# A change to a kernel

A Trainium2 kernel in Tile for eight cores. Each change is traced through the code before it is run; then its result is given, and at the end why.

## The inputs

From the reference program:

~~~python
D_MODEL = 1024
BATCH = 1
SEQ = 512
DEPTH = 2
CHUNK = 64
D_FF = 2816
SSD_WIDTH = D_MODEL // 2
SSD_HEAD_DIM = 64
SSD_HEADS = SSD_WIDTH // SSD_HEAD_DIM
SSD_GROUPS = 2
SSD_STATE = 64
SSD_CONV = 4
SSD_CONV_DIM = SSD_WIDTH + 2 * SSD_GROUPS * SSD_STATE
HG_WIDTH = D_MODEL - SSD_WIDTH
HG_HEADS = 8
HG_VAL_HEAD = HG_WIDTH // HG_HEADS
HG_KEY_HEAD = 64
HG_KEY_DIM = HG_HEADS * HG_KEY_HEAD
HG_CHUNK = 16
D_MIX = SSD_WIDTH + HG_WIDTH
D_PROJ = SSD_WIDTH + SSD_CONV_DIM + SSD_HEADS + 2 * HG_KEY_DIM + 2 * HG_WIDTH
NORM_EPS = 1e-6
kernel_name = "hymba_ssd_hgrn2_macaron_trunk"
_drawn_inputs = setup_float32
def setup_float32(seed: int = 0) -> dict:
    key = jax.random.key(0)
    ks = jax.random.split(key, 24)
    f32 = jnp.float32
    def nrm(k, shape, fan_in):
        return jax.random.normal(k, shape, f32) * (fan_in ** -0.5)
    def gain(k, shape):
        return 1.0 + 0.05 * jax.random.normal(k, shape, f32)
    u = jax.random.uniform(ks[11], (DEPTH, SSD_HEADS), f32)
    dt0 = jnp.exp(u * (jnp.log(0.1) - jnp.log(0.001)) + jnp.log(0.001))
    dt_bias = dt0 + jnp.log(-jnp.expm1(-dt0))
    return {
        "x": jax.random.normal(ks[0], (BATCH, SEQ, D_MODEL), f32),
        "ffn1_norm": gain(ks[1], (DEPTH, D_MODEL)),
        "ffn1_w_gate": nrm(ks[2], (DEPTH, D_MODEL, D_FF), D_MODEL),
        "ffn1_w_up": nrm(ks[3], (DEPTH, D_MODEL, D_FF), D_MODEL),
        "ffn1_w_down": nrm(ks[4], (DEPTH, D_FF, D_MODEL), D_FF),
        "mix_norm": gain(ks[5], (DEPTH, D_MODEL)),
        "w_in": nrm(ks[6], (DEPTH, D_MODEL, D_PROJ), D_MODEL),
        "ssd_conv_w": nrm(ks[7], (DEPTH, SSD_CONV, SSD_CONV_DIM), SSD_CONV),
        "ssd_conv_b": 0.02 * jax.random.normal(ks[8], (DEPTH, SSD_CONV_DIM), f32),
        "ssd_dt_bias": dt_bias,
        "ssd_a_log": jnp.log(jax.random.uniform(ks[9], (DEPTH, SSD_HEADS), f32, 1.0, 16.0)),
        "ssd_d": gain(ks[10], (DEPTH, SSD_HEADS)),
        "ssd_norm_w": gain(ks[12], (DEPTH, SSD_WIDTH)),
        "hg_lb_logits": 0.5 * jax.random.normal(ks[13], (DEPTH, HG_KEY_DIM), f32),
        "hg_norm_w": gain(ks[14], (DEPTH, HG_VAL_HEAD)),
        "w_out": nrm(ks[15], (DEPTH, D_MIX, D_MODEL), D_MIX),
        "ffn2_norm": gain(ks[16], (DEPTH, D_MODEL)),
        "ffn2_w_gate": nrm(ks[17], (DEPTH, D_MODEL, D_FF), D_MODEL),
        "ffn2_w_up": nrm(ks[18], (DEPTH, D_MODEL, D_FF), D_MODEL),
        "ffn2_w_down": nrm(ks[19], (DEPTH, D_FF, D_MODEL), D_FF),
        "final_norm": gain(ks[20], (D_MODEL,)),
    }
def setup_float32(seed=0):
    import zlib
    import numpy as np
    out = dict(_drawn_inputs(seed))
    spreads = {}
    factors = {'ssd_conv_b': 2.851}
    for name, (base, spread) in spreads.items():
        noise = np.random.default_rng([zlib.crc32(name.encode()), seed]).standard_normal(out[name].shape)
        drawn = base * np.exp(spread * noise) if base else spread * noise
        out[name] = __import__('jax').numpy.asarray(drawn.astype(out[name].dtype))
    for name, factor in factors.items():
        out[name] = (out[name] * factor).astype(out[name].dtype)
    return out
def setup_inputs():
    return {k: jnp.asarray(v).astype(jnp.bfloat16) for k, v in setup_float32(0).items()}
~~~

## The kernel

This version passes the check below.

~~~python
import numpy as np
import ml_dtypes
import concourse.bass as bass
from concourse import mybir
BF = mybir.dt.bfloat16
F32 = mybir.dt.float32
ACTF = mybir.ActivationFunctionType
ALU = mybir.AluOpType
EPS = 1e-6
SHARD = ("core_a", "core_b", "hbm")
NH = 2
HT = 512 // NH
TS = HT // 8
NB = HT // 128
FT = [(0, 128), (128, 128), (256, 96)]
C_HALF, C_TRI, C_STR, C_NEG, C_M16, C_NORM, C_CHK, C_ROWB = (0, 128, 256, 384, 512, 640, 704, 712)
C_N = 840
R_TA, R_TB, R_LB, R_YN, R_N = 0, 8, 16, 18, 34
def input_shard_spec():
    return {
        "ffn1_w_gate": (None, None, SHARD),
        "ffn1_w_up": (None, None, SHARD),
        "ffn1_w_down": (None, SHARD, None),
        "ffn2_w_gate": (None, None, SHARD),
        "ffn2_w_up": (None, None, SHARD),
        "ffn2_w_down": (None, SHARD, None),
    }
def _consts():
    c = np.zeros((128, C_N), np.float32)
    i = np.arange(128)
    c[:, C_HALF:C_HALF + 128] = 0.5 * np.eye(128)
    c[:, C_TRI:C_TRI + 128] = i[:, None] <= i[None, :]
    c[:, C_STR:C_STR + 128] = i[:, None] > i[None, :]
    c[:, C_NEG:C_NEG + 128] = -29952.0 * (i[:, None] > i[None, :])
    c[:, C_M16:C_M16 + 128] = (i[:, None] <= i[None, :]) & (i[:, None] // 16 == i[None, :] // 16)
    c[:64, C_NORM:C_NORM + 64] = 1.0 / 64
    c[64:, C_NORM:C_NORM + 64] = 1.0 / 256
    c[:, C_CHK:C_CHK + 8] = i[:, None] // 16 == np.arange(8)[None, :]
    c[[R_TB + 3, R_TB + 7], C_ROWB + 64:C_ROWB + 128] = 1.0
    return c.astype(ml_dtypes.bfloat16)
BIAS = {"F": 0.0, "M": 150.0, "T": 400.0, "U": 400.0}
class Op:
    def __init__(self, eng, fn, reads, writes, dur, lag=130):
        keys = lambda aps: {(ap.tensor.name, q) for ap in aps for q in range(ap.start_partition() // 64, (ap.start_partition() + ap.shape[0] + 63) // 64)}
        self.eng, self.fn, self.dur, self.lag = eng, fn, dur, 200 if eng == "P" else lag
        self.reads, self.writes = keys(reads), keys(writes)
class Lazy:
    def __init__(self, eng, name):
        self._eng, self._name = eng, name
    def __getattr__(self, meth):
        real, name = getattr(self._eng, meth), self._name
        def make(*a, **k):
            aps = [x for x in list(a) + list(k.values()) if isinstance(x, bass.AP)]
            n = 1
            for d in aps[0].shape[1:]:
                n *= d
            wide = n
            for x in aps[1:]:
                if "scan" in meth:
                    wide = 2 * n
            if name == "P":
                dur = max(16, 0.51 * n) * (4 if aps[-1].dtype == F32 else 1)
            elif name == "A":
                dur = 60 + 0.85 * n
            elif name == "G":
                dur = 60 + (0.87 if meth in ("memset", "tensor_copy") else 2.2) * n
            else:
                dur = 67 + (0.52 if meth == "tensor_scalar" else 1.04) * wide
            return Op(name, lambda: real(*a, **k), aps[1:] + ([aps[0]] if meth == "copy_predicated" else []), aps[:1], dur)
        return make
def kernel(tc, ins, outs):
    nc = tc.nc
    out = outs[0]
    V, A, P, SP, G = nc.vector, nc.scalar, nc.tensor, nc.sync, nc.gpsimd
    act = A.activation
    mm = P.matmul
    pid = nc.partition_id()
    grp = pid // 4
    groups = [list(range(8))]
    with tc.sbuf_pool(name="w", bufs=1) as wp, tc.sbuf_pool(name="k", bufs=2) as kp, \
            tc.psum_pool(name="ps", bufs=1) as pp:
        cst = wp.tile([128, C_N], BF, name="cst")
        rows = wp.tile([56, 128], BF, name="rows")
        rowb = wp.tile([R_N, 128], BF, name="rowb")
        xrow = wp.tile([64, 1024], BF, name="xrow")
        scb = wp.tile([128, 3, 2], BF, name="scb")
        identt = wp.tile([128, 128], BF, name="identt")
        ones1kt = wp.tile([128, 128], BF, name="ones1kt")
        onest = wp.tile([128, 64], BF, name="onest")
        onesf = wp.tile([128, 128], F32, name="onesf")
        epsc = wp.tile([128, 1], F32, name="epsc")
        ident, ones1k = identt[:], ones1kt[:]
        A.preload_act_table_set("natural_log_exp_and_others")
        cdram = nc.inline_tensor(_consts(), name="cst_tab")
        for h in range(NH):
            SP.dma_start(out=xrow[h * TS:(h + 1) * TS, :], in_=ins["x"][0, bass.ds(pid * TS + h * HT, TS), :])
        for n, nm in enumerate(("ffn1_norm", "mix_norm", "ffn2_norm")):
            A.dma_start(out=rows[n * 16:n * 16 + 16, :], in_=ins[nm][:, :].rearrange("l (k p) -> (l k) p", p=128))
        A.dma_start(out=rows[48:56, :], in_=ins["final_norm"][:].rearrange("(k p) -> k p", p=128))
        G.memset(identt[:], 0.0)
        G.affine_select(out=identt[:], in_=identt[:], compare_op=ALU.not_equal, fill=1.0, base=0,
                        pattern=[[-1, 128]], channel_multiplier=1)
        V.memset(ones1kt[:], 1.0 / 1024)
        V.memset(epsc[:], EPS)
        V.memset(onesf[:], 1.0)
        V.memset(onest[:], 1.0)
        brow = wp.tile([1, 2, 2, 128], BF, name="brow")
        oner = wp.tile([1, HT], BF, name="oner")
        V.memset(brow[:], 0.0)
        V.memset(oner[:], 1.0)
        Wgu, Wd, Wm, Wo = {}, {}, {}, {}
        todo = []
        pace = wp.tile([1, 4], BF, name="pace")
        def load(dst, src):
            todo.append((dst, src))
        def flush(n, gate=None):
            for _ in range(min(n, len(todo))):
                dst, src = todo.pop(0)
                if gate is not None:
                    SP.dma_start(out=pace[:], in_=gate)
                SP.dma_start(out=dst, in_=src)
        def load_ffn(l, n):
            g = wp.tile([128, 8, 704], BF, name=f"wgu{l}{n}")
            d = wp.tile([128, 3, 1024], BF, name=f"wd{l}{n}")
            wg = [ins[f"ffn{n}_w_{nm}"][l].rearrange("(k p) f -> p k f", p=128) for nm in ("gate", "up")]
            for j in range(2):
                for k in range(0, 8, 4):
                    load(g[:, k:k + 4, j * 352:j * 352 + 352], wg[j][:, k:k + 4, :])
            wd = ins[f"ffn{n}_w_down"]
            for k in range(2):
                load(d[:, k, :], wd[l, k * 128:k * 128 + 128, :])
            load(d[0:96, 2, :], wd[l, 256:352, :])
            Wgu[l, n], Wd[l, n] = g, d
        def load_mix(l):
            m = wp.tile([128, 8, 513], BF, name=f"wm{l}")
            w = ins["w_in"][l].rearrange("(k p) f -> p k f", p=128)
            cols = [(0, grp * 64 + 1024), (64, pid * 64 + 512), (128, grp * 64 + 1152), (192, pid * 64),
                    (256, pid * 64 + 2312), (320, pid * 64 + 1800), (384, pid * 64 + 2824), (448, pid * 64 + 1288)]
            for dst, src in cols:
                load(m[:, :, dst:dst + 64], w[:, :, bass.ds(src, 64)])
            load(m[:, :, 512:513], w[:, :, bass.ds(pid + 1280, 1)])
            Wm[l] = m
        def load_out(l):
            o = wp.tile([128, 8, 1024], BF, name=f"wo{l}", tag="wo")
            wo = ins["w_out"]
            for i, p0 in enumerate((64, 0)):
                w = wo[l, i * 512:i * 512 + 512, :].rearrange("(c p) n -> p c n", p=64)
                for c in range(0, 8, 4):
                    load(o[p0:p0 + 64, c:c + 4, :], w[:, c:c + 4, :])
            Wo[l] = o
        load_ffn(0, 1)
        flush(4)
        SP.dma_start(out=cst[:], in_=cdram[:, :])
        SP.dma_start(out=rowb[:], in_=cdram[0:R_N, C_ROWB:C_ROWB + 128])
        cw, cb = ins["ssd_conv_w"], ins["ssd_conv_b"]
        cwr = lambda s: cw[:, :, s].rearrange("l k c -> (l k) c")
        sB, sX, sC = bass.ds(grp * 64 + 512, 64), bass.ds(pid * 64, 64), bass.ds(grp * 64 + 640, 64)
        SP.dma_start(out=rowb[R_TA:R_TA + 8, 0:64], in_=cwr(sB))
        SP.dma_start(out=rowb[R_TA:R_TA + 8, 64:128], in_=cwr(sX))
        SP.dma_start(out=rowb[R_TB:R_TB + 8, 0:64], in_=cwr(sC))
        SP.dma_start(out=rowb[R_LB:R_LB + 2, 64:128], in_=ins["hg_lb_logits"][:, bass.ds(pid * 64, 64)])
        SP.dma_start(out=rowb[R_YN:R_YN + 16, 64:128], in_=ins["ssd_norm_w"][:, :].rearrange("l (c p) -> (l c) p", p=64))
        for l in range(2):
            SP.dma_start(out=rowb[R_YN + 8 * l:R_YN + 8 * l + 8, 0:64], in_=ins["hg_norm_w"][l:l + 1, :].to_broadcast([8, 64]))
        SP.dma_start(out=brow[0:1, :, 0, 0:64], in_=cb[:, sB].unsqueeze(0))
        SP.dma_start(out=brow[0:1, :, 0, 64:128], in_=cb[:, sX].unsqueeze(0))
        SP.dma_start(out=brow[0:1, :, 1, 0:64], in_=cb[:, sC].unsqueeze(0))
        for n, nm in enumerate(("ssd_a_log", "ssd_dt_bias", "ssd_d")):
            for l in range(2):
                SP.dma_start(out=scb[:, n, l:l + 1], in_=ins[nm][l:l + 1, bass.ds(pid, 1)].to_broadcast([128, 1]))
        load_mix(0)
        load_out(0)
        load_ffn(0, 2)
        load_ffn(1, 1)
        load_mix(1)
        half = cst[:, C_HALF:C_HALF + 128]
        tri = cst[:, C_TRI:C_TRI + 128]
        strict = cst[:, C_STR:C_STR + 128]
        negm = cst[:, C_NEG:C_NEG + 128]
        m16 = cst[:, C_M16:C_M16 + 128].bitcast(mybir.dt.uint16)
        chk = cst[:, C_CHK:C_CHK + 8]
        PB = {"F": 2, "M": 2, "B": 1}
        def psA(name, dt=F32, tag="M"):
            return pp.tile([128, 2, 256], dt, name=name, tag=tag, bufs=PB[tag])
        def psS(shape, name, dt=F32):
            return pp.tile(shape, dt, name=name, tag="S", bufs=2)
        def psR(shape, name, dt=F32):
            return pp.tile(shape, dt, name=name, tag="R", bufs=1)
        hrecv = [wp.tile([128, 8, 8, TS], BF, name=f"hrecv{h}") for h in range(NH)]
        precv = [wp.tile([128, 8, 8, TS], BF, name=f"precv{h}") for h in range(NH)]
        yrecv = [wp.tile([128, 8, TS], BF, name=f"yrecv{h}") for h in range(NH)]
        frecv = [wp.tile([128, 8, 256], BF, name=f"frecv{h}") for h in range(NH)]
        xT = [wp.tile([128, 8, TS], F32, name=f"xT{h}") for h in range(NH)]
        raw = [wp.tile([128, 2, 3 + 512], BF, name=f"raw{l}") for l in range(2)]
        SM = [wp.tile([128, NB, 128], BF, name=f"sm{i}") for i in range(NH)]
        for t in raw:
            G.memset(t[:, :, 0:3], 0.0)
        for t in SM:
            G.memset(t[:], 0.0)
        import contextlib
        stk = contextlib.ExitStack()
        stk.enter_context(tc.manual_schedule())
        shared = [t[:] for t in hrecv + precv + yrecv + frecv]
        with tc.collective(replica_groups=groups, shared_outs=shared, sems=2 + 4 * 3 * NH) as cc:
            nsem = [0]
            def exch_now(dst, src, **kw):
                s = cc.sems[nsem[0]]
                nsem[0] += 1
                inc = cc.remote_dma_broadcast_einops(dst, src, remote_sem=s, **kw)
                cc.wait_inc(s, inc, acquire=[dst])
            xps = psA("xps", BF)
            xp = xps[:].rearrange("p a b -> p (a b)").rearrange("p (k t) -> p k t", k=8)
            for k in range(8):
                P.transpose(xp[:, k, :], xrow[:, k * 128:(k + 1) * 128], ident[0:64, 0:64])
            for h in range(NH):
                V.tensor_copy(xT[h][:], xp[:, :, h * TS:(h + 1) * TS])
            tabp = psS([128, 56], "tabp", BF)
            tab = wp.tile([128, 56], F32, name="tab")
            P.transpose(tabp[:], rows[:], ident[0:56, 0:56])
            V.tensor_copy(tab[:], tabp[:])
            V, A, P, G = (Lazy(e, n) for e, n in ((nc.vector, "V"), (nc.scalar, "A"), (nc.tensor, "P"), (nc.gpsimd, "G")))
            act, mm = A.activation, P.matmul
            def exch(dst, src, **kw):
                return Op("G", lambda: exch_now(dst, src, **kw), [src], [dst], 100, 1300 if "rearrange" in kw and dst.shape[1] * dst.shape[2] <= 256 else 3400)
            def run(gen):
                for op in gen:
                    op.fn()
            def rsqrt_ms(dst, src, n0, n1):
                yield act(dst, src, ACTF.Ln, bias=epsc[n0:n1, 0:1])
                yield act(dst, dst, ACTF.Exp, scale=-0.5)
            def norm(h, widx, last=False):
                sq = kp.tile([128, 8, TS], BF, name="sq")
                yield act(sq[:], xT[h][:], ACTF.Square)
                xw = kp.tile([128, 8, TS], F32, name="xw")
                yield G.tensor_tensor(xw[:], xT[h][:], tab[:, widx * 8:widx * 8 + 8].unsqueeze(2).to_broadcast([128, 8, TS]), ALU.mult)
                st = psR([128, TS], "st")
                for k in range(8):
                    yield mm(st[:], lhsT=ones1k, rhs=sq[:, k, :], start=(k == 0), stop=(k == 7))
                rs = kp.tile([128, TS], F32, name="rs")
                yield from rsqrt_ms(rs[:], st[:], 0, 128)
                hs = kp.tile([128, 8, TS], BF, name="hs")
                yield V.tensor_tensor(hs[:], xw[:], rs[:].unsqueeze(1).to_broadcast([128, 8, TS]), ALU.mult)
                if not last:
                    yield exch(hrecv[h][:], hs[:], repeat="R p k t -> S p R k t")
                    return
                fo = kp.tile([128, 256], BF, name="fo")
                fp = psR([128, 1, 256], "fp", BF)
                for q in range(4):
                    for j in range(2):
                        yield P.transpose(fp[32 * q:32 * q + 32, 0, j * 128:j * 128 + 128], hs[:, 2 * q + j, :], ident,
                                    tile_position=(0, 32 * q))
                yield V.tensor_copy(fo[:], fp[:, 0, :])
                yield exch(frecv[h][:], fo[:], repeat="R p f -> S p R f")
                for q in range(4):
                    SP.dma_start(out=out[0, h * HT:(h + 1) * HT, q * 256:q * 256 + 256].rearrange("(r p) f -> p r f", p=TS),
                                 in_=frecv[h][32 * q:32 * q + 32])
            run(norm(0, 0))
            flush(3)
            run(norm(1, 0))
            flush(2)
            tb = wp.tile([128, R_N], F32, name="tb")
            diag = wp.tile([128, 2, 2, 4, 128], BF, name="diag")
            scf = wp.tile([128, 3, 2], F32, name="scf")
            acol = wp.tile([128, 2], F32, name="acol")
            diagD = wp.tile([128, 2, 64], BF, name="diagD")
            lbw = wp.tile([128, 8], F32, name="lbw")
            w = lambda i, n=1: lbw[64:128, i:i + n]
            lbc, lnoml = w(4), w(6)
            def setup_pe():
                V, A, P = nc.vector, nc.scalar, nc.tensor
                tbp = psS([128, R_N], "tbp", BF)
                P.transpose(tbp[:], rowb[:], ident[0:R_N, 0:R_N])
                V.tensor_copy(tb[:], tbp[:])
                for l in range(2):
                    for j in range(2):
                        for k in range(4):
                            c = (R_TA, R_TB)[j] + 4 * l + k
                            V.tensor_scalar(diag[:, l, j, k, :], ident, tb[:, c:c + 1], None, ALU.mult)
            def setup_act():
                V, act = nc.vector, nc.scalar.activation
                V.tensor_copy(scf[:], scb[:])
                act(acol[:], scf[:, 0, :], ACTF.Exp)
                V.tensor_scalar(acol[:], acol[:], -1.0, None, ALU.mult)
                V.memset(diagD[:], 0.0)
                for l in range(2):
                    V.tensor_scalar(diagD[64:128, l, :], ident[64:128, 64:128], scf[64:128, 2, l:l + 1], None, ALU.mult)
                L0, L1 = tb[64:128, R_LB:R_LB + 1], tb[64:128, R_LB + 1:R_LB + 2]
                V.tensor_tensor(w(0), L0, L1, ALU.max)
                V.tensor_tensor(w(1), L0, w(0), ALU.subtract)
                V.tensor_tensor(w(2), L1, w(0), ALU.subtract)
                act(w(1, 2), w(1, 2), ACTF.Exp)
                V.tensor_tensor(w(3), w(1), w(2), ALU.add)
                V.reciprocal(w(3), w(3))
                V.tensor_tensor(w(4), w(2), w(3), ALU.mult)
                V.tensor_tensor(w(5), w(1), w(3), ALU.mult)
                act(w(6), w(5), ACTF.Ln)
            def ffn(l, n, h, tag):
                g, d = Wgu[l, n], Wd[l, n]
                hr = hrecv[h]
                a = kp.tile([128, 3, HT], BF, name=f"a{h}", bufs=1)
                npace = 2 if (l, n, h) == (0, 1, 0) else 1
                def glu(fi, ps):
                    M = FT[fi][1]
                    e = kp.tile([128, HT], F32, name=f"e{h}")
                    yield act(e[0:M], ps[0:M, 0, :], ACTF.Exp, scale=-1.0)
                    up = kp.tile([128, HT], BF, name=f"up{h}")
                    yield act(up[0:M], ps[0:M, 1, :], ACTF.Copy)
                    gs = kp.tile([128, HT], F32, name=f"gs{h}")
                    yield V.tensor_scalar(e[0:M], e[0:M], 1e18, None, ALU.min)
                    yield V.tensor_tensor(gs[0:M], up[0:M], ps[0:M, 0, :], ALU.mult)
                    yield act(e[0:M], e[0:M], ACTF.Ln, bias=1.0)
                    yield act(e[0:M], e[0:M], ACTF.Exp, scale=-1.0)
                    yield V.tensor_tensor(a[0:M, fi, :], gs[0:M], e[0:M], ALU.mult)
                    flush(npace, a[0:1, fi, 0:4])
                prev = None
                for fi, (f0, M) in enumerate(FT):
                    ps = psA("gu", tag=tag)
                    for j in range(2):
                        for k in range(8):
                            yield mm(ps[0:M, j, :], lhsT=g[:, k, j * 352 + f0:j * 352 + f0 + M], rhs=hr[:, :, k, :],
                               start=(k == 0), stop=(k == 7))
                        if j == 0 and fi > 0:
                            yield from glu(fi - 1, prev)
                        if j == 1 and fi == 2:
                            yield from glu(fi, ps)
                    prev = ps
                snd = kp.tile([128, 8, 8, TS], BF, name=f"snd{h}", bufs=1)
                dn = {}
                def down(q, fis):
                    if q not in dn:
                        dn[q] = psA("dn", tag=tag)
                    for j in range(2):
                        dc = 2 * q + j
                        for fi in fis:
                            M = FT[fi][1]
                            yield mm(dn[q][:, j, :], lhsT=d[0:M, fi, dc * 128:dc * 128 + 128], rhs=a[0:M, fi, :],
                               start=(fi == 0 and j == 0), stop=(fi == 2 and j == 1))
                def evac(q):
                    for j in range(2):
                        dst = snd[:, :, 2 * q + j, :]
                        src = dn[q][:, j, :].rearrange("p (s t) -> p s t", s=8)
                        if j == 0:
                            yield V.tensor_copy(dst, src)
                        else:
                            yield act(dst, src, ACTF.Copy)
                    flush(npace, snd[0:1, 0, 2 * q + 1, 0:4])
                yield from down(0, (0, 1))
                yield from down(1, (0, 1))
                yield from down(0, (2,))
                yield from evac(0)
                yield from down(1, (2,))
                yield from evac(1)
                yield from down(2, (0, 1, 2))
                yield from evac(2)
                yield from down(3, (0, 1, 2))
                yield from evac(3)
                yield exch(precv[h][:], snd[:], rearrange="R p S k t -> S p R k t")
            def ffn_tail(h, widx, last=False):
                ps = psR([128, 8, TS], "red")
                for r in range(8):
                    yield mm(ps[:], lhsT=half, rhs=precv[h][:, r, :, :], start=(r == 0), stop=(r == 7))
                yield V.tensor_tensor(xT[h][:], xT[h][:], ps[:], ALU.add)
                yield from norm(h, widx, last)
            SS32 = [wp.tile([64, 64], F32, name=f"ss32_{l}") for l in range(2)]
            HS32 = [wp.tile([128, 64], F32, name=f"hs32_{l}") for l in range(2)]
            def mix(l, h):
                m, hr = Wm[l], hrecv[h]
                W = lambda nm, dt=F32, fr=HT: kp.tile([128, fr], dt, name=nm, bufs=1)
                if (l, h) == (0, 0):
                    setup_act()
                def proj(ps, j, c0):
                    for k in range(8):
                        yield mm(ps[:, j, :], lhsT=m[:, k, c0 + j * 128:c0 + j * 128 + 128], rhs=hr[:, :, k, :],
                           start=(k == 0), stop=(k == 7))
                psb = psA("pb", tag="B")
                eb = kp.tile([128, 2, HT], F32, name="eb", bufs=1)
                ef, egq = eb[64:128, 0, :], eb[:, 1, :]
                f = psb[64:128, 0, :]
                KV = W("KV", BF)
                yield from proj(psb, 0, 256)
                yield act(ef, f, ACTF.Exp, scale=-1.0)
                yield V.tensor_scalar(ef, ef, 1e18, None, ALU.min)
                yield from proj(psb, 1, 256)
                l1T = W("l1T"); l1 = l1T[64:128]
                yield act(l1, ef, ACTF.Ln, bias=1.0)
                if l == 1:
                    l2T = W("l2T"); l2 = l2T[64:128]
                    yield act(l2, ef, ACTF.Ln, bias=1.0, scale=lbc)
                yield act(egq, psb[:, 1, :], ACTF.Exp, scale=-1.0)
                tT = W("tT"); t = tT[64:128]
                yield V.tensor_tensor(t, l1, f, ALU.add)
                psa = psA("pa")
                rw = raw[l]
                r0 = 3 + HT * h
                yield from proj(psa, 0, 0)
                yield V.tensor_scalar(egq, egq, 1e18, None, ALU.min)
                yield act(KV[0:64, :], psb[0:64, 0, :], ACTF.Copy)
                BT = W("BT"); B = BT[64:128]
                for b in range(NB):
                    s_ = slice(b * 128, b * 128 + 128)
                    if l == 0:
                        yield V.tensor_tensor_scan(B[:, s_], onesf[64:128, :], l1[:, s_], 0.0, ALU.mult, ALU.subtract)
                    else:
                        yield V.tensor_tensor_scan(B[:, s_], l2[:, s_], l1[:, s_], 0.0, ALU.add, ALU.subtract)
                yield act(egq, egq, ACTF.Ln, bias=1.0)
                yield act(rw[:, 0, r0:r0 + HT], psa[:, 0, :], ACTF.Copy)
                yield from proj(psa, 1, 0)
                yield act(rw[:, 1, r0:r0 + HT], psa[:, 1, :], ACTF.Copy)
                yield act(egq, egq, ACTF.Exp, scale=-1.0)
                Bc = B.rearrange("p (c i) -> p c i", i=16)
                B4 = B.rearrange("p (b c i) -> p b c i", c=8, i=16)
                bmT = W("bmT"); bm = bmT[64:128]
                yield V.tensor_tensor(bm.rearrange("p (c i) -> p c i", i=16), Bc,
                                Bc[:, :, 7:8].to_broadcast([64, HT // 16, 16]), ALU.subtract)
                RT = kp.tile([128, NB, 8], F32, name="RT"); R = RT[64:128]
                yield V.tensor_tensor(R[:, :, 0:7], B4[:, :, 1:8, 7], B4[:, :, 0:7, 7], ALU.subtract)
                yield V.tensor_tensor(R[:, :, 7], B4[:, :, 7, 15], B4[:, :, 7, 7], ALU.subtract)
                yield V.tensor_tensor(t, t, bm, ALU.add)
                psr = psS([1, HT], "psr")
                for k in range(8):
                    yield mm(psr[:], lhsT=m[:, k, 512:513], rhs=hr[:, :, k, :], start=(k == 0), stop=(k == 7))
                dtr = kp.tile([1, HT], F32, name="dtr", bufs=1)
                keT = W("keT", BF); ke = keT[64:128]
                yield act(ke, t, ACTF.Exp, scale=-1.0, **({"bias": lnoml} if l == 1 else {}))
                yield act(R, R, ACTF.Exp)
                yield act(dtr[:], psr[:], ACTF.Copy)
                yield V.tensor_tensor(KV[64:128, :].rearrange("p (c i) -> p c i", i=16),
                                ke.rearrange("p (c i) -> p c i", i=16),
                                R.rearrange("p b c -> p (b c)").unsqueeze(2).to_broadcast([64, HT // 16, 16]), ALU.mult)
                RR = kp.tile([128, NB, 64, 8], F32, name="RR", bufs=1)
                yield G.tensor_copy(RR[64:128], R.unsqueeze(2).to_broadcast([64, NB, 64, 8]))
                yield G.memset(RR[64:128, :, :, 0:1], 0.0)
                psc = psA("pc")
                for j in range(2):
                    yield mm(psc[:, j, :], lhsT=brow[0:1, l, j, :], rhs=oner[:], start=True, stop=False)
                    for k in range(4):
                        yield mm(psc[:, j, :], lhsT=diag[:, l, j, k, :], rhs=rw[:, j, r0 - 3 + k:r0 - 3 + k + HT],
                           start=False, stop=(k == 3))
                ec = kp.tile([128, 2, HT], F32, name="ec", bufs=1)
                e1T = W("e1T"); e1 = e1T[64:128]
                yield act(e1, bm, ACTF.Exp)
                yield act(ec[:], psc[:], ACTF.Exp, scale=-1.0)
                sgq = W("sgq", BF)
                yield V.tensor_tensor(sgq[:], egq, psb[:, 1, :], ALU.mult)
                q = sgq[64:128]
                qeT = W("qeT", BF); qe = qeT[64:128]
                yield V.tensor_tensor(qe, e1, q, ALU.mult)
                psd = psS([128, NB], "psd")
                for b in range(NB):
                    yield mm(psd[:, b:b + 1], lhsT=dtr[0:1, b * 128:b * 128 + 128], rhs=onesf[0:1, 0:1], start=True, stop=True)
                dts = kp.tile([128, 8, NB], F32, name="dts")
                D = lambda i: dts[:, i, :]
                yield V.tensor_scalar(D(0), psd[:], scf[:, 1, l:l + 1], None, ALU.add)
                tpk = psS([128, NB, 128], "tpk", BF)
                for b in range(NB):
                    yield P.transpose(tpk[:, b, :], KV[:, b * 128:b * 128 + 128], ident)
                vk = kp.tile([128, NB, 128], BF, name="vk", bufs=1)
                yield act(vk[:], tpk[:], ACTF.Copy)
                yield V.scalar_tensor_tensor(D(1), D(0), -1.0, D(0), ALU.mult, ALU.min)
                yield act(D(2), D(1), ACTF.Exp)
                yield act(D(2), D(2), ACTF.Ln, bias=1.0)
                yield V.tensor_scalar(ec[:], ec[:], 1e18, None, ALU.min)
                Ve = kp.tile([128, NB, 64, 8], BF, name="Ve", bufs=1)
                for b in range(NB):
                    yield (V if b == 0 else G).tensor_tensor(Ve[:, b], vk[:, b, 0:64].unsqueeze(2).to_broadcast([128, 64, 8]),
                                                       chk.unsqueeze(1).to_broadcast([128, 64, 8]), ALU.mult)
                yield act(ec[:], ec[:], ACTF.Ln, bias=1.0)
                scp = psS([128, NB, 128], "scp")
                for b in range(NB):
                    s_ = slice(b * 128, b * 128 + 128)
                    yield mm(scp[:, b, :], lhsT=ke[:, s_], rhs=qe[:, s_], start=True, stop=True)
                sm = SM[h]
                yield V.copy_predicated(sm[:], m16.unsqueeze(1).to_broadcast([128, NB, 128]), scp[:])
                yield V.scalar_tensor_tensor(D(3), D(0), 0.0, D(2), ALU.max, ALU.add)
                yield V.tensor_scalar(D(4), D(3), acol[:, l:l + 1], None, ALU.mult)
                hib = kp.tile([128, NB], BF, name="hib")
                yield V.tensor_copy(hib[:], D(4))
                yield V.tensor_tensor(D(5), D(4), hib[:], ALU.subtract)
                yield act(ec[:], ec[:], ACTF.Exp, scale=-1.0)
                U = [psA("U0", tag="B"), psA("U1")]
                U = [u[:].rearrange("p a b -> p (a b)") for u in U]
                ST = kp.tile([128, NB, 64, 8], BF, name="ST", bufs=1)
                def scan(b):
                    yield mm(U[b][64:128, :], lhsT=vk[:, b, 64:128], rhs=Ve[:, b], start=True, stop=True)
                    yield V.tensor_tensor_scan(ST[64:128, b].rearrange("p v c -> p (v c)"), RR[64:128, b].rearrange("p v c -> p (v c)"),
                                         U[b][64:128, :], 0.0, ALU.mult, ALU.add)
                yield from scan(0)
                Tt = kp.tile([128, 2, NB, 128], BF, name="Tt", bufs=1)
                for b in range(NB):
                    yield act(Tt[:, 0, b, :], tri, ACTF.Copy, scale=D(4)[:, b:b + 1])
                    yield act(Tt[:, 1, b, :], tri, ACTF.Copy, scale=D(5)[:, b:b + 1])
                sab = kp.tile([128, 2, HT], BF, name="sab")
                yield V.tensor_tensor(sab[:], ec[:], psc[:], ALU.mult)
                eBT = W("eBT"); eB = eBT[64:128]
                yield act(eB, B, ACTF.Exp)
                sd = psA("sd")
                T2 = lambda i: Tt[:, i].rearrange("p b t -> p (b t)")
                yield mm(sd[:, 0, :], lhsT=strict, rhs=T2(0), start=True, stop=False)
                yield mm(sd[:, 0, :], lhsT=strict, rhs=T2(1), start=False, stop=False)
                yield mm(sd[:, 0, :], lhsT=ident, rhs=negm.unsqueeze(1).to_broadcast([128, NB, 128]), start=False, stop=True)
                yield mm(sd[0:64, 1, :], lhsT=onest[:], rhs=T2(0), start=True, stop=False)
                yield mm(sd[0:64, 1, :], lhsT=onest[:], rhs=T2(1), start=False, stop=True)
                Lm = kp.tile([128, NB, 128], F32, name="Lm", bufs=1)
                yield act(Lm[:].rearrange("p b t -> p (b t)"), sd[:, 0, :], ACTF.Exp)
                Ea = kp.tile([64, NB, 128], F32, name="Ea", bufs=1)
                yield act(Ea[:].rearrange("p b t -> p (b t)"), sd[0:64, 1, :], ACTF.Exp)
                qBT = W("qBT", BF); qB = qBT[64:128]
                yield G.tensor_tensor(qB, eB, q, ALU.mult)
                yield from scan(1)
                cbp = psS([128, NB, 128], "cbp")
                for b in range(NB):
                    s_ = slice(b * 128, b * 128 + 128)
                    yield mm(cbp[:, b, :], lhsT=sab[0:64, 0, s_], rhs=sab[0:64, 1, s_], start=True, stop=True)
                Gm = kp.tile([128, NB, 128], BF, name="Gm", bufs=1)
                yield V.tensor_tensor(Gm[:], Lm[:], cbp[:], ALU.mult)
                tps = psS([128, NB, 128], "tps", BF)
                for b in range(NB):
                    yield P.transpose(tps[:, b, :], sab[:, 0, b * 128:b * 128 + 128], ident)
                Bx = kp.tile([128, NB, 128], BF, name="Bx", bufs=1)
                yield V.tensor_tensor(Bx[:, :, 0:64], tps[:, :, 0:64], Lm[:, :, 127:128].to_broadcast([128, NB, 64]), ALU.mult)
                yield V.tensor_tensor(Bx[:, :, 64:128], tps[:, :, 64:128], D(3).unsqueeze(2).to_broadcast([128, NB, 64]), ALU.mult)
                CE = kp.tile([64, NB, 128], BF, name="CE", bufs=1)
                yield G.tensor_tensor(CE[:].rearrange("p b t -> p (b t)"), Ea[:].rearrange("p b t -> p (b t)"), sab[0:64, 1, :], ALU.mult)
                O = psA("O", tag="B")[:, 0, :]
                Hn = HS32[l][64:128]
                def inner_h(b):
                    first = (h == 0 and b == 0)
                    s_ = slice(b * 128, b * 128 + 128)
                    Oh = O[0:64, s_]
                    yield mm(Oh, lhsT=vk[:, b, 0:64], rhs=sm[:, b, :], start=True, stop=False)
                    if not first:
                        yield mm(Oh, lhsT=Hb[l][64:128, :], rhs=qB[:, s_], start=False, stop=False)
                    for c in range(1, 8):
                        c_ = slice(b * 128 + c * 16, b * 128 + c * 16 + 16)
                        yield mm(O[0:64, c_], lhsT=ST[64:128, b, :, c - 1], rhs=qe[:, c_], start=False, stop=(c == 7))
                    if first:
                        yield V.tensor_copy(Hn, ST[64:128, b, :, 7])
                    else:
                        yield V.scalar_tensor_tensor(Hn, Hn, eB[:, b * 128 + 127:b * 128 + 128], ST[64:128, b, :, 7], ALU.mult, ALU.add)
                    Hb[l] = kp.tile([128, 64], BF, name="Hb")
                    yield act(Hb[l][64:128], Hn, ACTF.Copy)
                def inner_s(b, cp):
                    first = (h == 0 and b == 0)
                    s_ = slice(b * 128, b * 128 + 128)
                    Oy = O[64:128, s_]
                    yield mm(Oy, lhsT=Bx[:, b, 64:128], rhs=Gm[:, b, :], start=True, stop=False)
                    yield mm(Oy, lhsT=diagD[:, l, :], rhs=sab[:, 0, s_], start=False, stop=first)
                    if not first:
                        yield mm(Oy, lhsT=Sb[l][:], rhs=CE[:, b, :], start=False, stop=True)
                    if first:
                        yield V.tensor_copy(SS32[l][:], cp[:, b, :])
                    else:
                        yield V.scalar_tensor_tensor(SS32[l][:], SS32[l][:], Ea[:, b, 127:128], cp[:, b, :], ALU.mult, ALU.add)
                    Sb[l] = kp.tile([64, 64], BF, name="Sb")
                    yield act(Sb[l][:], SS32[l][:], ACTF.Copy)
                yield from inner_h(0)
                cp = psS([64, NB, 64], "cp")
                for b in range(NB):
                    yield mm(cp[:, b, :], lhsT=Bx[:, b, 0:64], rhs=Bx[:, b, 64:128], start=True, stop=True)
                yield from inner_s(0, cp)
                yield from inner_h(1)
                yield from inner_s(1, cp)
                osq = kp.tile([64, HT], BF, name="osq", bufs=1)
                yield act(osq[:], O[0:64, :], ACTF.Square)
                ys = kp.tile([128, HT], BF, name="ys")
                yield V.tensor_tensor(ys[64:128, :], O[64:128, :], sab[64:128, 1, :], ALU.mult)
                og = kp.tile([64, HT], F32, name="og", bufs=1)
                yield V.tensor_tensor(og[:], O[0:64, :], sgq[0:64, :], ALU.mult)
                hst = psS([64, HT], "hst")
                yield mm(hst[:], lhsT=cst[0:64, C_NORM:C_NORM + 64], rhs=osq[:], start=True, stop=True)
                hrs = kp.tile([64, HT], F32, name="hrs", bufs=1)
                yield from rsqrt_ms(hrs[:], hst[:], 0, 64)
                yield V.tensor_tensor(ys[0:64, :], og[:], hrs[:], ALU.mult)
                yield exch(yrecv[h][:], ys[:].rearrange("p (s t) -> p s t", s=8), rearrange="R p S t -> S p R t")
            Sb, Hb = {}, {}
            def mix_tail(l, h, widx):
                yr = yrecv[h]
                ysq = kp.tile([128, 8, TS], BF, name="ysq")
                yield act(ysq[64:128], yr[64:128], ACTF.Square)
                yst = psR([128, 2, TS], "yst")
                for j in range(4):
                    yield mm(yst[64:128], lhsT=cst[64:128, C_NORM:C_NORM + 64],
                       rhs=ysq[64:128].rearrange("p (g j) t -> p g j t", g=2)[:, :, j, :], start=(j == 0), stop=(j == 3))
                yw = kp.tile([128, 8, TS], BF, name="yw")
                c = R_YN + 8 * l
                yield V.tensor_tensor(yw[:], yr[:], tb[:, c:c + 8].unsqueeze(2).to_broadcast([128, 8, TS]), ALU.mult)
                yrs = kp.tile([128, 2, TS], F32, name="yrs")
                yield from rsqrt_ms(yrs[64:128], yst[64:128], 64, 128)
                for g in range(2):
                    yield V.tensor_tensor(yw[64:128, 4 * g:4 * g + 4, :], yw[64:128, 4 * g:4 * g + 4, :],
                                    yrs[64:128, g, :].unsqueeze(1).to_broadcast([64, 4, TS]), ALU.mult)
                ps = psR([128, 8, TS], "red")
                for dc in range(8):
                    for c in range(8):
                        yield mm(ps[:, dc, :], lhsT=Wo[l][:, c, dc * 128:dc * 128 + 128], rhs=yw[:, c, :], start=(c == 0), stop=(c == 7))
                yield V.tensor_tensor(xT[h][:], xT[h][:], ps[:], ALU.add)
                if l == 0 and h == NH - 1:
                    load_out(1)
                    load_ffn(1, 2)
                yield from norm(h, widx)
            def stage(h):
                for l in range(2):
                    late = h == 0 or l == 1
                    yield "F", lambda t, l=l: ffn(l, 1, h, t), ("M", "F") if h == 0 else ("F",)
                    yield "T", lambda t, l=l: ffn_tail(h, 2 + l), ("T",)
                    yield "M", lambda t, l=l: mix(l, h), ("M",)
                    yield "U", lambda t, l=l: mix_tail(l, h, 4 + l), ("T",)
                    yield "F", lambda t, l=l: ffn(l, 2, h, t), ("F", "M") if late else ("F",)
                    yield "T", lambda t, l=l: ffn_tail(h, (1 if l == 0 else 6), last=(l == 1)), ("T",)
            eng = {"P": 0.0, "V": 0.0, "A": 0.0, "G": 0.0}
            wrote, used, last = {}, {}, {}
            def start(op):
                t = eng[op.eng]
                for key in op.reads:
                    if not (op.eng == "P" and last.get(key) == "P"):
                        t = max(t, wrote.get(key, 0.0))
                for key in op.writes:
                    if not (op.eng == "P" and last.get(key) == "P"):
                        t = max(t, wrote.get(key, 0.0))
                    t = max(t, used.get(key, 0.0))
                return t
            def issue(op):
                t = start(op)
                eng[op.eng] = t + op.dur
                done = t + op.dur + op.lag
                for key in op.reads:
                    used[key] = max(used.get(key, 0.0), t + op.dur + 60)
                for key in op.writes:
                    wrote[key], last[key] = done, op.eng
                op.fn()
            stages = [stage(h) for h in range(NH)]
            cur, head, holder = [None] * NH, [None] * NH, {}
            gens, held = [None] * NH, [None] * NH
            def advance(h):
                while True:
                    if cur[h] is None:
                        cur[h] = next(stages[h], None)
                        if cur[h] is None:
                            head[h] = None
                            return
                        head[h] = "lock"
                    nm, make, tags = cur[h]
                    if head[h] == "lock":
                        free = [t for t in tags if t not in holder]
                        if not free:
                            return
                        held[h] = free[0]
                        holder[free[0]] = h
                        gens[h] = make(free[0])
                    head[h] = next(gens[h], None)
                    if head[h] is not None:
                        return
                    del holder[held[h]]
                    cur[h] = None
            begun = 0
            for h in range(NH):
                advance(h)
            while any(x is not None for x in head):
                for h in range(NH):
                    if head[h] == "lock":
                        advance(h)
                est = [(start(x) - BIAS[cur[h][0]], cur[h][0] == "F", h) for h, x in enumerate(head) if isinstance(x, Op)]
                h = min(est)[2]
                issue(head[h])
                advance(h)
                begun += 1
                if begun == 16:
                    setup_pe()
        stk.close()
~~~

## The check

Each version is built for the chip and then run in the instruction-level simulator with its race detector on. The run must end, and the outputs must be finite and agree with the reference within bounds. A version can fail by a data race, a semaphore race, a deadlock, NaN or inf, wrong values, a read of memory that it has not written, or a refusal by the build. The simulator fills memory that was never written with NaN and refuses most reads of bytes that still belong to an earlier tile. Tile gives a tile its slot at its first write; tiles of one tag take their slots in the order in which the code first writes them, while other ready work may be reordered; a deadlock over slots is found when the kernel is built. The race detector takes semaphore waits and drains, with what follows from them, as order. Queue order serves between TensorE's matmuls and transposes, except in the row-tile case below; on another engine it does not order a compute instruction's write after an earlier compute instruction's read, whatever the distance. It also counts as data races, when nothing orders them, two engines on one PSUM bank and 32-partition quadrant, reads included; two matmuls from different row tiles of one tiling mode into one bank and quadrant; and two Pool instructions in which different Q7 cores both read or both write the same 16 partitions, the cores being counted from each operand's start partition. A wait on an engine's compute instruction covers its earlier compute instructions. Most reads of SBUF or PSUM bytes last written under another tensor's name are refused, padding included.

## Change 1, to the kernel above

~~~diff
--- before.py
+++ after.py
@@ -150,7 +150,7 @@
             Wo[l] = o
         load_ffn(0, 1)
         flush(4)
-        SP.dma_start(out=cst[:], in_=cdram[:, :])
+        load(cst[:], cdram[:, :])
         SP.dma_start(out=rowb[:], in_=cdram[0:R_N, C_ROWB:C_ROWB + 128])
         cw, cb = ins["ssd_conv_w"], ins["ssd_conv_b"]
         cwr = lambda s: cw[:, :, s].rearrange("l k c -> (l k) c")
@@ -255,6 +255,7 @@
                     SP.dma_start(out=out[0, h * HT:(h + 1) * HT, q * 256:q * 256 + 256].rearrange("(r p) f -> p r f", p=TS),
                                  in_=frecv[h][32 * q:32 * q + 32])
             run(norm(0, 0))
+            flush(1, hrecv[0][0:1, 0, 0, 0:4])
             flush(3)
             run(norm(1, 0))
             flush(2)
~~~

### Trace

1. The hunks:
- Hunk 1 replaces the direct `SP.dma_start(out=cst[:], in_=cdram[:, :])` by a `todo` entry. It touches the SBUF tile `cst` [128, 840] bf16 and the order of the queue.
- Hunk 2 adds `flush(1, hrecv[0][0:1, 0, 0, 0:4])` after `run(norm(0, 0))`. It pops one entry behind a copy into `pace`, which reads 4 elements of the shared buffer `hrecv[0]`.

2. Is `cst` loaded before its first read? `load_ffn(0, 1)` appends 4 gate/up entries and 3 down entries, and `flush(4)` pops the first 4. `todo` is then wd0, wd1, wd2, cst, followed by 9 entries of `load_mix(0)`. After the change `flush(1, ...)` pops wd0 and `flush(3)` pops wd1, wd2, cst. `flush(2)` pops the first two of `load_mix(0)`, as it did originally. The total of popped entries rises by one, matching the one added, so every later pop takes the same entry as before.

3. Who reads `cst` early? The names `half`, `tri`, `m16` and `chk` are only views. `norm` uses `ones1k` and `tab`, and `setup_pe` uses `rowb`, which is still loaded directly from `cdram`. The first real read is `lhsT=half` in `ffn_tail`, emitted after the pop. Tile then makes that matmul wait for the load, which closes this hunk.

4. Is the new gate legal? `hrecv[0]` is [128, 8, 8, 32] bf16, so the slice is [1, 4], the same shape and dtype as `pace`. It is a plain copy on SP between SBUF tiles.

5. Is the slice written before it is read? `run(norm(0, 0))` emits `exch(hrecv[h][:], ...)`, whose `cc.wait_inc(s, inc, acquire=[dst])` stands on Pool. Tile orders the SP read after that acquire. The bytes carry the `hrecv[0]` name and hold broadcast data, so this is no unwritten read. Pool's wait needs only other cores' norm 0, and none of that needs wd0, so no cycle arises.

6. What overwrites `hrecv[0]` next? `ffn_tail(0, 2)` ends in `norm`, which again broadcasts into `hrecv[0]` on all eight cores. Locally, Tile can hold this core's own send behind its own pace read. A peer's write into this core is held only by what the peer has received. The 26 semaphores equal the 26 exchanges (13 per half), so the printed code leaves no separate acknowledgement per exchange.

7. How are ordinary reads of `hrecv[0]` protected? Matmuls of `ffn(0, 1, 0)` read it, glu produces `a`, the down products are evacuated into `snd`, and `exch(precv[h][:], snd[:], ...)` sends it. A peer needs that part of `precv[0]` before its `ffn_tail` can reach the next broadcast. Data flow therefore puts every matmul read before the peer's overwrite.

8. Does the pace read have such a path? Its result `pace` is read by nobody. SP's order is pace1, wd0, wd1, wd2, cst, two w_in loads, then pace2 in glu. The Trainium skill's DMA page says that descriptors through one engine are pipelined and that placement on one queue is no substitute for a completion semaphore. The down matmuls wait for wd0 to wd2, whose completion does not prove that pace1 finished.

9. Could the rewrite of `pace` close it? pace2 writes the same tile, so SP waits for pace1 there. The question becomes who waits on SP after that before the `precv[0]` send. Following loads go to `wm0`, first used in `mix(0, 0)`, later than the send. Gate reads of `a` and `snd` concern slices that are not rewritten in this ffn: `a` at fi=0 against later fi=1, 2, and `snd` column 2q+1 against larger columns. No edge comes back to PE, V, ACT or Pool before the send.

10. Do older gates share this? They read `a` and `snd`, which only the local core writes, so Tile's local edges suffice. The SP stores from `frecv[h]` read shared memory too, but each `frecv` is received once. Only the new gate reads a shared buffer that is received again.

11. Weighed: the moved `cst` load closes by program order and by Tile's waits. The pace read of `hrecv[0]` against a peer's second broadcast has no chain of semaphores in the printed lines. In time the read is likely long finished, so the values should be right, but a detector that counts only semaphore order should report a data race. What the collective adds inside `remote_dma_broadcast_einops` is left out, which keeps some doubt. The forecast is a data race on `hrecv[0]`.

Verdict before the run: it fails with a data race (chance of passing: 30 in 100).

### Result

The version failed with a data race.

~~~text
concourse.bass_interp.WorkerRaceCondition: Worker process crashed during simulation: 2 (exit code 1), 3 (exit code 1), 4 (exit code 1), 5 (exit code 1), 6 (exit code 1), 7 (exit code 1), 8 (exit code 1)
Worker 2 raised bass_rust.RaceCondition: Multi-core race on hrecv0_170: prior op issued by core 1, current op issued by core 0 (detected on core 1)
WRITE(hrecv0_170) without proper synchronization with prior op READ(hrecv0_170) that updates DMAHW3_88 to 64, but this WRITE only waited on DMAHW3_88 >= 48. The prior op is SDMA packets on HWDGE queue of SP (qSPDynamicHW) engines 0,1,2,3 (#23 on engine 0).
Prior Instruction I-228 :  SP DMACopy wait:S[DMAHW3_88]>=48 out=[dt.bfloat16@pace_139_set:[[4, 1], [1, 4], [1, 1]]] in=[dt.bfloat16@hrecv0_170_set:[[2048, 1], [1, 4], [1, 1]]] queue=qSPDynamicHW mode=Copy oob_is_err=True cce_op=AluOpType.bypass single_packet=False ant_dge_precooked=False  update:S[DMAHW3_88]+=16 layer=timed_kernel
Current Instruction I-562 :  PL RemoteDMABroadcastHostgenTriggerAnt wait:S[DVE_88]>=52 out=[dt.bfloat16@hrecv0_170_set:[[2048, 128], [1, 2048]]] in=[dt.bfloat16@hs_557_set:[[256, 128], [1, 256]]] contiguous_bytes=512 remote_sem=104 remote_sem_name=collective_3_88 local_sem_update=SyncUpdate(sync_type='semaphore', id=127, ant_name='DMAHOSTGEN0_88', update_mode='sem-add-imm', update_value=16, update_reg=None) src_stride_d=0 src_stride_i=262144 src_stride_j=0 dst_stride_s=512 dst_stride_i=262144 dst_stride_j=0 dim_i=128 dim_j=1 dst_shared=False cce=0 cce_dtype=0 replica_group_size=8 port_peer_onl [cut]
Prior Instruction Traceback:
File "kernel.py", line 258, in kernel
flush(1, hrecv[0][0:1, 0, 0, 0:4])
File "kernel.py", line 120, in flush
SP.dma_start(out=pace[:], in_=gate)
Current Instruction Traceback:
File "kernel.py"
~~~

## Trying a fix

Steps 6 to 9 found it: core 1's I-228, the SP copy from `hrecv[0]` into `pace`, raises DMAHW3_88 to 64; core 0's rewrite, I-562, is ordered only behind 48. A repair needs that shared read on an engine whose later work the `precv[0]` send awaits.

~~~diff
--- before.py
+++ after.py
@@ -112,4 +112,5 @@
         todo = []
         pace = wp.tile([1, 4], BF, name="pace")
+        seen = wp.tile([1, 4], BF, name="seen")
         def load(dst, src):
             todo.append((dst, src))
@@ -256,5 +257,6 @@
                                  in_=frecv[h][32 * q:32 * q + 32])
             run(norm(0, 0))
-            flush(1, hrecv[0][0:1, 0, 0, 0:4])
+            nc.vector.tensor_copy(seen[:], hrecv[0][0:1, 0, 0, 0:4])
+            flush(1, seen[:])
             flush(3)
             run(norm(1, 0))
~~~

The vector engine now reads `hrecv[0]` before its `snd` evacuations. The `precv[0]` send waits for those, which covers the earlier read, and peers need that send before rebroadcasting. SP reads only local `seen`, so the arrival gate stays. Waiting on norm 0 before norm 1 makes no cycle, since every core sends norm 0 first. One small tile adds little space; an unseen fault around the moved `cst` load is the remaining doubt. Chance of passing: 91 in 100.

The patched version passed the check.

The run confirms that moving the shared read onto the vector engine closes the race, and that the moved `cst` load and the extra small tile are accepted; the patched version was not run on a chip. This cures the fault. The move is one repair, not the only one that the rule allows: the try's "needs" is too strict, since work that waits for the `pace` copy and stands before the `precv[0]` send would also make a chain. SP still waits for the arrival through `seen`. Given up is an overlap: the vector work of `norm(1, 0)`, and so its broadcast, now stands behind the arrival of `hrecv[0]`.

## Why change 1 failed

The deciding rule is in the message: a peer's write needs a semaphore chain from the read it replaces. Before the change only the matmuls of `ffn(0, 1, 0)` read `hrecv[0]` in that span, and they have such a chain through `a`, `snd` and `precv[0]`. The vector copy joins the same chain, because the `snd` evacuations follow it on its engine.

On a chip only the checker objects: I-228 ran on engines 0 to 3, wd0 follows it on the same SP queue and, with 128 partitions, uses all 16 engines; the Trainium skill's DMA page states that when a later descriptor completes, an earlier one has finished reading. The `down` matmuls wait for wd0 before the `precv[0]` send.

The trace in hindsight. The forecast was right. Steps 6 to 9 decided it. Step 5 is false in "stands on Pool" and "Pool's wait": by default `cc.wait_inc` executes nothing, and this core's later accesses of the acquired buffer wait. Step 8 is false in "does not prove that pace1 finished" as far as the read counts: wd0's completion on the same engines proves pace1's read done, and the detector did not count that here, for core 0's write. Step 9 is incomplete in "Following loads go to `wm0`": 7 entries are left for it and the gates of `ffn(0, 1, 0)` pop 14, so some go to `wo0` and `wgu02`, which are also first used after the send. The counts hold on recount: 4 and 3 entries, 9 in `load_mix`, 13 exchanges per half, 26 semaphores. Step 11 left open what the broadcast adds inside; the message settles that it adds no order here. The patched version passed with the arrival gate kept, so the fault was the shared read that no work before the `precv[0]` send waited for, not the gate on arrival itself.

To carry over. When a DMA gate is changed to read a buffer that peers push into again, check that its read is ordered before something this core sends that the peer awaits before its next push; here the checker did not take the completion of a later DMA on the same queue as that order; a gate on a locally written tile needs only local order, and an engine whose later work feeds that send can copy the shared bytes into such a tile.
